# A change to a kernel

A Trainium2 kernel in raw Bass. Each change is traced through the code before it is run; then its result is given, and at the end why.

## The inputs

From the reference program:

~~~python
D_MODEL = 2048
BATCH = 1
SEQ = 256
DEPTH = 2
N_A_LAYERS = DEPTH // 2
N_B_LAYERS = DEPTH - N_A_LAYERS
SSM_WIDTH = D_MODEL // 2
SSM_GROUP = 16
SSM_GROUPS = SSM_WIDTH // SSM_GROUP
SSM_STATE = 64
DT_MIN = 0.001
DT_MAX = 0.1
N_HEADS = 16
HEAD_DIM = 128
N_KV_HEADS = 4
HEADS_PER_KV = N_HEADS // N_KV_HEADS
ATTN_WIDTH = N_HEADS * HEAD_DIM
KV_WIDTH = N_KV_HEADS * HEAD_DIM
N_BRANCH = 3
CMP_BLOCK = 32
CMP_STRIDE = 16
SEL_BLOCK = 64
N_SELECT = 16
WINDOW = 512
Q_BLOCK = 64
B_IN_WIDTH = ATTN_WIDTH * (1 + N_BRANCH) + N_BRANCH * N_HEADS
LN_EPS = 1e-5
DEEPNORM_ALPHA = (2 * DEPTH) ** 0.25
DEEPNORM_BETA = (8 * DEPTH) ** -0.25
MASK_VALUE = -1e30
FORCE_SCORE = 1e6
DEPTH_2 = 1
DIFF_WIDTH = D_MODEL // 2
SB_WIDTH = D_MODEL - DIFF_WIDTH
DIFF_QK_DIM = 64
DIFF_V_DIM = 2 * DIFF_QK_DIM
DIFF_HEADS = DIFF_WIDTH // DIFF_V_DIM
SB_HEAD_DIM = 128
SB_HEADS = SB_WIDTH // SB_HEAD_DIM
D_FF = 4 * D_MODEL
ROPE_THETA = 500000.0
ROPE_FRACTION_DEN = 4
BLOCK_Q = 128
def setup_inputs(seed=0):
    out = dict(first_inputs(seed))
    for name, value in second_inputs(seed + 1).items():
        if name != "x":
            out[name + "_2"] = value
    return out
def setup_inputs(seed=0):
    import zlib
    import numpy as np
    out = dict(_drawn_inputs(seed))
    spreads = {}
    factors = {'a_lam_re': 64.0,
     'a_b_re': 3.596,
     'a_b_im': 3.661,
     'a_c_re': 3.674,
     'a_c_im': 3.496,
     'a_b_glu': 38.178,
     'cmp_pos_k': 61.542,
     'cmp_pos_v': 8.0,
     'lambda_q1_2': 8.0,
     'lambda_k1_2': 8.0}
    for name, (base, spread) in spreads.items():
        noise = np.random.default_rng([zlib.crc32(name.encode()), seed]).standard_normal(out[name].shape)
        drawn = base * np.exp(spread * noise) if base else spread * noise
        out[name] = jnp.asarray(drawn.astype(out[name].dtype))
    for name, factor in factors.items():
        out[name] = (out[name] * factor).astype(out[name].dtype)
    return out
~~~

## The kernel

This version passes the check below. Parts that the changes do not touch are left out, as marked.

~~~python
import math
import numpy as np
import concourse.bass as bass
from concourse import mybir
F32 = mybir.dt.float32
F32R = mybir.dt.float32r
ALU = mybir.AluOpType
ACT = mybir.ActivationFunctionType
AX_X = mybir.AxisListType.X
P = 128
TOK = 256
NT = TOK // P
DM = 2048
KT = DM // P
COLS = 512
# ... lines 16 to 21 left out
PH, NB = 4, TOK // 4
QST = NST // 4
HEADS, KVH, HD = 16, 4, 128
NCMP, CSTRIDE, CBLOCK = 15, 16, 32
# ... lines 26 to 32 left out
PI_A = 6.28125
PI_B = float(np.float32(TWO_PI - PI_A - (TWO_PI - PI_A) % (2.0 ** -20)))
PI_C = float(np.float32(TWO_PI - PI_A - PI_B))
NEG, BIG = -1e30, 3e38
# ... lines 37 to 43 stand in the diff
G_BOUT, G_QKV, G_WOUT, G_MLP = 32, 36, 48, 52
N_UNITS = 82
LAST_ROOT, LAST_TILE = 6, 3
OUT_ORDER = ([(c, k) for c in range(2) for k in range(6)] + [(c, k) for k in (6, 7) for c in range(2)]
# ... lines 48 to 52 left out
ROTARY_AT = [(1, 6), (1, 7), (2, 1), (2, 3), (7, 3), (7, 7), (8, 3), (8, 5)]
PARTNER = [(r + 8) % 16 if r < 16 else r for r in range(32)]
PORTIONS = [(0, 0, 4), (0, 4, 4), (1, 0, 2), (1, 2, 2), (1, 4, 4), (0, 8, 4), (1, 8, 4), (0, 12, 4), (1, 12, 4)]
class Steps:
    def __init__(self, eng, sem):
        self.eng, self.sem, self.base, self.n = eng, sem, 0, 0
    def inc(self, ins):
        ins.then_inc(self.sem, 1)
        self.n += 1
        return self.base + self.n
    def wait(self, value=None):
        self.eng.wait_ge(self.sem, self.base + self.n if value is None else value)
    def link(self, ins):
        self.inc(ins)
        self.wait()
_CONST = {}
_at = 0
for _name, _width in [("ident", P), ("steps", 16), ("causal", 3 * P), ("strict", P), ("later", P), ("ones", P),
                      ("cos", TOK), ("sin", TOK), ("cmp_bias", NT * 16), ("cmp_valid", NT * 16)]:
# ... lines 72 to 78 left out
        at, width = _CONST[name]
        c[:, at:at + width] = value.reshape(P, width)
    row, col = np.arange(P)[:, None], np.arange(P)[None, :]
# ... lines 82 to 103 left out
def build(nc, ins, out):
# ... lines 105 to 110 left out
    def sem(name):
        return ctx.enter_context(nc.semaphore(name))
    K1 = 1024
    RAW = at("raw", [P, SLOTS, 2, COLS], F32, base)
# ... lines 115 to 118 left out
    X = at("x_rows", [P, NT, DM], F32, base + 96 * K1)
# ... lines 120 to 132 left out
    END = 207 * K1 + 500
# ... lines 134 to 136 left out
    PT = small("param_cols", [P, 2, P])
    TMP = small("transposed_tmp", [P, 2, 2, TOK])
    def const(name):
        a, w = _CONST[name]
        return CST[:, a:a + w]
    ID = const("ident")
# ... lines 143 to 149 left out
    TINY = small("tiny", [P, 2])
    MS = small("mean_squares", [P, 8])
    HNC = small("head_gains", [P, 2])
    ssm = region(157 * K1, END)
    UT = ssm("u_cols", [P, CB, PH, NB])
    YT = ssm("y_cols", [P, CB, TOK])
# ... lines 156 to 160 left out
    KD = ssm("tap_blocks", [P, 2, 3, P])
# ... lines 162 to 167 left out
    UP = [at(f"u_phases{i}", [P, QST, NB], F32, placed["y_cols"] + (4 + 2 * i) * K1) for i in range(2)]
# ... lines 169 to 174 left out
    core = region(112 * K1, 144 * K1)
    BT = core("b_rows", [P, QST, 2, P])
    BU = core("block_inputs", [P, 2, QST, NB])
    T1 = core("products_a", [P, 2, QST * NB])
    T2 = core("products_b", [P, 2, QST * NB])
# ... lines 180 to 190 stand in the diff
    KVS = comp("kv_sums", [P, 10, COLS])
    KVC = at("kv_cmp", [P, 2, 2, CSTRIDE, TOK // CSTRIDE, 2, KVH], F32R, base + 112 * K1)
    GB = comp("gain_bias_half", [P, 2, DM // 2])
    HS = comp("cmp_rows", [P, 2, P])
    HC = comp("cmp_hidden", [P, 2, 16, KVH])
    W2 = comp("cmp_w2", [P, 2, HD])
    nsa = region(kv_end, END)
    OB = nsa("branch_out", [P, 3, NT, COLS])
    ZB = nsa("z_tmp", [P, NT, COLS])
# ... lines 200 to 212 stand in the diff
           at("gate_w_low", [P, KT, GATES], F32R, base + kv_end + 6 * K1)]
    HN = at("normed_rows", [P, NT, DM], F32, base + 173 * K1)
    GB2 = at("gain_bias", [P, 2, DM], F32, base + 181 * K1)
    SQR = at("row_squares_out", [P, COLS], F32, base + 203 * K1)
    att = region(157 * K1, END)
    DQ = att("diff_q_cols", [P, 4, TOK])
    DK = att("diff_k_halves", [P, 2, 4, TOK])
    DV = att("diff_v_rows", [P, NT, COLS])
    SQ = att("sb_q_cols", [P, 4, TOK])
    SK = att("sb_k_cols", [P, 4, TOK])
    SV = att("sb_v_rows", [P, NT, COLS])
# ... lines 224 to 230 left out
    SM = att("head_small", [P, 2, 24])
    RR = att("root_columns", [P, TOK])
    KR = att("diff_k_cols", [P, 4, TOK])
# ... lines 234 to 240 left out
    ACC = [ctx.enter_context(nc.psum_tensor(f"acc{i}", [P, NT, COLS], F32)) for i in range(2)]
    BANKS = [ctx.enter_context(nc.psum_tensor(f"banks{i}", [P, 2, COLS], F32)) for i in range(2)]
    BK = [BANKS[i // 2][:, i % 2, :] for i in range(4)]
# ... lines 244 to 249 left out
    act_part = sem("act_part")
# ... lines 251 to 277 left out
    comp_full, comp_act, comp_dve = sem("comp_full"), sem("comp_act"), sem("comp_dve")
    gate_split, gate_full, gate_tanh = sem("gate_split"), sem("gate_full"), sem("gate_tanh")
    gw_in = sem("gw_in")
    s_full, nm_ready, p_ready = sem("s_full"), sem("nm_ready"), sem("p_ready")
    t_full, pt_ready, o_full, o_read = sem("t_full"), sem("pt_ready"), sem("o_full"), sem("o_read")
# ... lines 283 to 306 left out
    C_FILL, Q_FILL = 0, 2
# ... lines 308 to 321 left out
    def _(sp):
        def slot(unit, s, src, view=None):
# ... lines 324 to 327 left out
            dst = RAW[:, s, :, :] if view is None else view
            sp.dma_start(dst, src).then_inc(raw_in[s], 16)
        def unit_wide(unit, w, col0, row0=0):
# ... lines 331 to 350 left out
        def u_phases(q):
# ... lines 352 to 356 left out
            for k in range(PH):
                for s4 in range(4):
                    dst = UP[q % 2].rearrange("p (b s) n -> p b s n", b=2)[32 * k:32 * k + 32, :, s4, :]
                    sp.dma_start(dst, UT[32 * s4:32 * s4 + 32, 2 * q:2 * q + 2, PH - 1 - k, :]).then_inc(u_in[q - 1], 16)
# ... lines 361 to 374 left out
        for u, c in enumerate(KV_COL):
# ... lines 376 to 378 left out
            for s in range(SLOTS):
                w1 = ins["cmp_w1_k" if s < 4 else "cmp_w1_v"]
                src = w1[bass.ds(1024 * (s % 4), 1024), :].rearrange("(i d) e -> d i e", d=HD)
# ... lines 382 to 407 left out
    def _(pe):
        def tick(tau, s, mode, pair, kt, start, stop, xh, xl):
            k = s % SPLIT
            pe.wait_ge(lo_ready, tau + 1)
            for j in range(2):
                first, last = start and j == 0, stop and j == 1
                for n, (xa, wa) in enumerate(((xh, WH), (xh, WL), (xl, WH))):
# ... lines 415 to 418 left out
                    else:
                        for m in range(4):
                            ins_ = nc.tensor.matmul(ACC[pair][:, m // 2, (m % 2) * TOK:(m % 2 + 1) * TOK],
                                                    wa[:, k, j, m * P:(m + 1) * P], xa[:, kt + j, :],
                                                    start=first and n == 0 and m % 2 == 0, stop=last and n == 2,
                                                    skip_group_check=True)
            ins_.then_inc(slot_used, 1)
        def gemm(unit, group, mode, xh=XH, xl=XL, ready=None, extras=None, s0=0, s1=SLOTS, kt0=0, parity=None):
# ... lines 427 to 450 left out
        def tile_turn(first, n, rows=0):
# ... lines 452 to 468 left out
        def transposes(first, rows, ready=None, i0=0, i1=8):
# ... lines 470 to 484 left out
        def whole_tick(s):
            pe.wait_ge(raw_in[s], 16)
            pe.wait_ge(tr_tmp, TR_X + s + 1)
            for j in range(2):
                kt = 2 * s + j
                for m in range(4):
                    ins_ = nc.tensor.matmul(ACC[0][:, m // 2, (m % 2) * TOK:(m % 2 + 1) * TOK], RAW[:, s, j, m * P:(m + 1) * P],
                                            XF[kt // 8][:, kt % 8, :], start=kt == 0 and m % 2 == 0, stop=kt == KT - 1,
                                            skip_group_check=True)
# ... lines 494 to 506 left out
        def c_turn(n):
            bank = ring(C_FILL + n)
# ... lines 509 to 519 left out
        def b_turn(q):
            pe.wait_ge(bb_spread, q + 1)
            for n in range(4):
                bank = ring(b_fill(q, n))
# ... lines 524 to 527 left out
        def u_turn():
            bank = ring(u_fill())
# ... lines 530 to 536 left out
        def bu(q):
# ... lines 538 to 542 left out
            for ri in range(2):
                bank = ring(bu_fill(q, ri))
# ... lines 545 to 548 left out
        def taps(q):
            pe.wait_ge(cx_first, q + 1)
            pe.wait_ge(cx_spread, q + 1)
            bank = ring(tap_fill(q))
# ... lines 553 to 660 left out
        pe.wait_ge(comp_dve, 2)
        for kv_ in range(2):
            for s4 in range(4):
                s = 4 * kv_ + s4
                pe.wait_ge(lo_ready, (U_KV + 3) * SLOTS + s + 1)
# ... lines 666 to 696 left out
        pe.wait_ge(comp_dve, 3)
# ... lines 698 to 705 left out
        nc.tensor.transpose(BK[2][:, P:P + 32], PR[0:32, 1, :], ID[0:32, 0:32])
        for t in range(NT):
            ins_ = nc.tensor.transpose(BK[2][:, t * GATES:(t + 1) * GATES], GT[0:GATES, t * P:(t + 1) * P], ID[0:GATES, 0:GATES])
        ins_.then_inc(gate_full, 1)
        def rows_turn(g):
            pe.wait_ge(rows_ready, g + 1)
            for i in range(2):
                for j in range(2):
                    for t in range(NT):
                        h = 2 * i + j
                        ins_ = nc.tensor.transpose(BK[i][:, (j * NT + t) * P:(j * NT + t + 1) * P],
                                                   YB[:, t, h * P:(h + 1) * P], ID)
                ins_.then_inc(tr_full, 1)
        def group(g, more):
            def scores(n):
                if n == 0:
                    pe.wait_ge(acc_free, g * 4 + (G_NSA + 1))
                if n < 2:
# ... lines 724 to 749 stand in the diff
                ins_.then_inc(t_full, 1)
            def values(n):
# ... lines 752 to 763 stand in the diff
                ins_.then_inc(o_full, 1)
            for j in range(3):
                def attend(s, j=j):
                    i = 8 * j + s
                    if 2 <= i < 12:
# ... lines 769 to 775 stand in the diff
                gemm(g * 4 + (U_NSA + 4), g * 4 + (G_NSA + 4), "cols", parity=0)
            if more:
                rows_turn(g)
        for g in range(4):
            group(g, g < 3)
# ... lines 781 to 793 left out
        def root_columns():
            pe.wait_ge(root_diag, 1)
            for t_ in range(NT):
                ins_ = nc.tensor.matmul(BK[3][:, t_ * P:(t_ + 1) * P], const("ones"), RD[:, t_, :], start=True, stop=True)
            ins_.then_inc(root_cols, 1)
        def diff_scores(n):
# ... lines 800 to 808 left out
            for m in range(2):
                for t in range(NT):
                    lo, w = (0, P) if t == 0 else (P, TOK)
# ... lines 812 to 833 left out
        def head_turn(order, turned):
            pe.wait_ge(on_dve, order + 1)
            bank = BK[3] if order % 8 < 4 else BK[2]
# ... lines 837 to 851 left out
        def sb_sums(n):
# ... lines 853 to 857 left out
            nc.tensor.matmul(BK[1][:, P:TOK], const("ones"), c[:, TOK:384], start=False, stop=True,
                             skip_group_check=True).then_inc(sb_summed, 1)
# ... lines 860 to 918 left out
        def wide(unit, free, pairs, ready=None, extras=None):
# ... lines 920 to 956 left out
    def _(act):
# ... lines 958 to 968 left out
        def unit(base_=0, first=None, extras=None, ticks=SLOTS):
            for s in range(ticks):
                high(base_)
                if s == 0 and first is not None:
                    first()
                if extras is not None:
                    extras(s)
# ... lines 976 to 986 left out
        for dst, src in rows:
# ... lines 988 to 1007 left out
        def c_copy(n):
            bank = filled(C_FILL + n)
# ... lines 1010 to 1041 left out
        def b_copy(q):
            for n in range(4):
                bank = filled(b_fill(q, n))
# ... lines 1045 to 1047 left out
        def u_turned():
            bank = filled(u_fill())
            nc.scalar.activation(UP[0][:, :, :].rearrange("p s n -> p (s n)"), bank[:, :], ACT.Copy).then_inc(ring_read, 1)
        def bu_copy(q):
            if q:
                act.wait_ge(inputs_read, q)
            for ri in range(2):
                bank = filled(bu_fill(q, ri))
                nc.scalar.activation(BU[:, ri, :, :].rearrange("p s n -> p (s n)"), bank[:, :], ACT.Copy).then_inc(ring_read, 1)
        def taps_copy(q):
            bank = filled(tap_fill(q))
# ... lines 1059 to 1062 left out
            for s4 in range(4):
                h = slice(32 * s4, 32 * s4 + 32)
                dst = KD.rearrange("p b d c -> p (b d) c")[h, :, 32 * s4:32 * s4 + 32]
# ... lines 1066 to 1073 left out
        def decay(q):
            if q >= 2:
                act.wait_ge(scanned, q - 1)
            nc.scalar.activation(DECAY[:, q % 2, :, 1:NB], SP[:, 6, 8 * q:8 * q + 8].unsqueeze(2).to_broadcast([P, QST, NB - 1]),
                                 ACT.Copy).then_inc(decay_ready, 1)
# ... lines 1079 to 1086 left out
        def z_epilogue(zu):
            for b in range(2):
                if b == 0:
                    done(SLOTS * (zu + 3))
                nc.scalar.activation(ZT[:, 4 * zu + 2 * b:4 * zu + 2 * b + 2, :].rearrange("p m t -> p (m t)"),
                                     ACC[zu][:, b, :], ACT.Tanh, scale=0.5).then_inc(act_part, 1)
# ... lines 1093 to 1095 left out
        def beside(tau):
            if tau == 0:
                params_copy(1, 1)
                act.wait_ge(params_done, 1)
                nc.scalar.activation(SP[:, 0, :], PT[:, 1, 64:96], ACT.Exp).then_inc(tab_act, 1)
# ... lines 1101 to 1103 left out
            if tau == 1:
                act.wait_ge(tab_dve, 1)
                nc.scalar.activation(SP[:, 1, :], SP[:, 3, :], ACT.Exp)
                nc.scalar.activation(SP[:, 6, :], SP[:, 3, :], ACT.Exp, scale=float(PH)).then_inc(tab_act, 1)
            if tau == 2:
                act.wait_ge(tab_dve, 2)
                nc.scalar.activation(SP[:, 4:6, :], SP[:, 4:6, :], ACT.Sin, scale=SINK).then_inc(tab_act, 1)
# ... lines 1111 to 1124 left out
            if tau == 5:
                act.wait_ge(tab_dve, 3)
                nc.scalar.activation(BASE[:, :, :, :], BASE[:, :, :, :], ACT.Sin, scale=SINK).then_inc(tab_act, 1)
# ... lines 1128 to 1195 left out
        for c in range(2):
# ... lines 1197 to 1199 left out
            for m in range(4):
                bias = PT[:, 0, 72 + 4 * c + m:73 + 4 * c + m]
                if c == 0 and m == 0:
                    act.wait_ge(glu_bias, 1)
                nc.scalar.activation(ACC[c][:, m // 2, (m % 2) * TOK:(m % 2 + 1) * TOK], ACC[c][:, m // 2, (m % 2) * TOK:(m % 2 + 1) * TOK],
                                     ACT.Tanh, scale=0.5, bias=bias).then_inc(act_part, 1)
# ... lines 1206 to 1208 left out
        def tile_turned(first, m, row, gain, bias):
# ... lines 1210 to 1213 left out
            for kt in range(k0, k0 + width):
                j = kt - k0
                ins_ = nc.scalar.activation(TMP[:, m % 2, :, :].rearrange("p j t -> p (j t)")[:, j * P:(j + 1) * P],
                                            BK[k0 // 4][:, kt % 4 * P:(kt % 4 + 1) * P], ACT.Identity,
                                            scale=PT[:, row, gain + kt:gain + kt + 1], bias=PT[:, row, bias + kt:bias + kt + 1])
            ins_.then_inc(tr_tmp, 1)
        for m in range(9):
            tile_turned(TR_X1, m, 0, 0, 16)
            if m in (4, 6, 7):
# ... lines 1223 to 1229 stand in the diff
            for k in range(4):
                b, half = divmod(k, 2)
                if k < 3:
                    act.wait_ge(kv_added, 3 * n + k + 1)
                else:
                    act.wait_ge(acc_free, G_KV + n + 1)
                nc.scalar.activation(KVC[:, n, half, :, :, 0, 2 * b:2 * b + 2].rearrange("p i n h -> p h n i"),
                                     KVS[:, 4 * n + k, :].rearrange("p (h n i) -> p h n i", h=2, i=CSTRIDE), ACT.Copy).then_inc(kv_high, 1)
# ... lines 1238 to 1244 stand in the diff
                nc.scalar.activation(KVS[0:8 * NCMP, 8 + kv_, 0:2 * P], BK[kv_][0:8 * NCMP, 0:2 * P], ACT.Copy).then_inc(comp_act, 1)
        def comp_hidden(s):
            if s != 2:
                return
            act.wait_ge(comp_turned, 1)
            for i in range(2):
                nc.scalar.activation(HC[:, i, 0:NCMP, :].rearrange("p n h -> p (n h)"), BK[2][:, 64 * i:64 * i + NCMP * KVH],
                                     ACT.Gelu_apprx_tanh).then_inc(comp_act, 1)
        unit(first=comp_rows, extras=comp_hidden)
        unit(first=lambda: half_copy(U_KV + 4, G_KV + 3, VS[:, 0, :]))
        unit(first=lambda: half_copy(U_KV + 5, G_KV + 4, flat(KW[:, 0:2, :])))
        unit(first=lambda: half_copy(U_KV + 6, G_KV + 5, VW[:, 0, :]))
        act.wait_ge(gate_full, 1)
        nc.scalar.activation(GT[0:GATES, :], BK[3][0:GATES, 0:TOK], ACT.Tanh, scale=0.5).then_inc(gate_tanh, 1)
        def rows_copy(g):
            for i in range(2):
                m = g * 2 + (TR_Y + i)
                act.wait_ge(tr_full, m + 1)
                act.wait_ge(split_done, m - 1)
                nc.scalar.activation(TMP[:, i, :, :], BK[i].rearrange("p (j t) -> p j t", j=2)[:, :, :], ACT.Copy).then_inc(tr_tmp, 1)
        def group(g, more, base_):
            def probs(n):
# ... lines 1267 to 1286 stand in the diff
                act.wait_ge(slot_used, g * 32 + SLOTS * (U_NSA + 2 + j))
                if j:
                    act.wait_ge(z_used, g * 3 + j)
                for t in range(NT):
                    nc.scalar.activation(ZB[:, t, :], ACC[(1 + j) % 2][:, t, :], ACT.Tanh, scale=0.5).then_inc(z_tanh, 1)
# ... lines 1292 to 1307 left out
        def q_epilogue(g):
            act.wait_ge(slot_used, g * 32 + SLOTS * (U_NSA + 5))
            nc.scalar.activation(flat(QT[:, 0:2, :]), ACC[0][:, 0, :], ACT.Copy, scale=HD ** -0.5).then_inc(act_part, 1)
        done(SLOTS * (U_NSA + 1))
        nc.scalar.activation(flat(QT[:, 0:2, :]), ACC[0][:, 0, :], ACT.Copy, scale=HD ** -0.5).then_inc(act_part, 1)
# ... lines 1313 to 1332 left out
        def lambda_powers():
            act.wait_ge(lam_dve, 1)
            nc.scalar.activation(LSM[:, 0:2], LSM[:, 0:2], ACT.Exp).then_inc(lam_act, 1)
        def raw_epilogue(n):
            unit_ = U_QKV + [0, 1, 6, 7][n]
            dst = (DQ, KR)[n % 2]
# ... lines 1339 to 1341 left out
            for b in range(2):
                nc.scalar.activation(flat(dst[:, 2 * b:2 * b + 2, :]), ACC[n % 2][:, b, :], ACT.Copy,
                                     scale=64 ** -0.5 if n % 2 == 0 else 1.0).then_inc(rot_raw, 1)
        def qkv_epilogue(n):
# ... lines 1346 to 1351 left out
            dst = {2: DV[:, 0, :], 5: SV[:, 0, :]}[kind]
# ... lines 1353 to 1363 left out
        def head_copy(kind, order):
            act.wait_ge(tr_full, TR_MIX + order + 1)
            act.wait_ge(split_done, TR_MIX + order - 1)
            nc.scalar.activation(TMP[:, order % 2, 0, :], BK[2 if kind else 3][:, 0:TOK], ACT.Identity, bias=0.0,
                                 scale=HNC[:, kind:kind + 1]).then_inc(tr_tmp, 1)
        def second_stage(kind, j, i):
            for h in range(4):
                n = 4 * j + h
                order = 8 * j + (0 if kind == "diff" else 4) + h
                if kind == "diff":
                    if i == 4 * h:
                        for m in range(2):
                            dst = (P1, P2)[m]
# ... lines 1377 to 1379 left out
                            for t in range(NT):
                                lo, w = (0, P) if t == 0 else (P, TOK)
                                ins_ = nc.scalar.activation(dst[:, n % 2, lo:lo + w], BK[m][:, lo:lo + w], ACT.Exp,
                                                            bias=SM[:, n % 2, 2 * m + t:2 * m + t + 1], scale=-1.0,
                                                            accum_out=SM[:, n % 2, 4 + 2 * m + t:5 + 2 * m + t])
                            ins_.then_inc(a_act, 1)
                    if i == 4 * h + 2:
# ... lines 1387 to 1389 left out
                        nc.scalar.activation(PT2[:, n % 2, :], BK[2][:, 0:384], ACT.Copy).then_inc(b_act, 1)
# ... lines 1391 to 1394 left out
                else:
                    if i == 4 * h:
                        act.wait_ge(sb_abs, n + 1)
                        a = SA[:, n % 2, :]
                        nc.scalar.activation(a, a, ACT.Exp).then_inc(sb_act, 1)
                        act.wait_ge(sb_act, 3 * n + 1)
                        nc.scalar.activation(a, a, ACT.Ln, bias=1.0).then_inc(sb_act, 1)
                    if i == 4 * h + 4:
                        act.wait_ge(f_dve, 2 * n + 2)
                        nc.scalar.activation(SA[:, n % 2, :], SB[:, n % 2, :], ACT.Exp).then_inc(sb_act, 1)
# ... lines 1405 to 1426 left out
        def gained(chunk):
            for i in (2 * chunk, 2 * chunk + 1):
                act.wait_ge(tr_full, TR_H2 + i + 1)
                for j in range(2):
                    kt = 2 * i + j
                    ins_ = nc.scalar.activation(XH[:, kt, :], BK[i % 4][:, j * TOK:(j + 1) * TOK], ACT.Copy,
                                                scale=PT[:, 0, 48 + kt:49 + kt])
# ... lines 1434 to 1487 left out
    def _(v):
        steps = Steps(v, dve_steps)
        seen = [SLOTS]
        V = nc.vector
# ... lines 1492 to 1499 left out
        def unit(base_=0, first=None, extras=None, ticks=SLOTS):
            for s in range(ticks):
                low(base_)
                if s == 0 and first is not None:
                    first()
                if extras is not None:
                    extras(s)
        def flat(x):
            return x.rearrange("p m t -> p (m t)")
        def negated(scores, t, smallest):
            mask = const("causal")[:, 0:P] if t == 0 else const("causal")[:, P:3 * P]
            return V.tensor_tensor_reduce(scores, scores, mask, -1.0, BIG, ALU.add, ALU.min, accum_out=smallest)
# ... lines 1512 to 1517 left out
        def split(high, low_, src, sem_=None):
# ... lines 1519 to 1527 left out
        def split_turned(first, i0=0, i1=8):
# ... lines 1529 to 1646 left out
        both = [P, 2, QST * NB]
# ... lines 1648 to 1708 left out
        def beside(tau):
# ... lines 1710 to 1761 left out
            if tau == 13:
                v.wait_ge(params_done, 2)
                V.tensor_scalar(PT[:, 0, 72:80], PT[:, 0, 72:80], 0.5, None, ALU.mult, ALU.bypass).then_inc(glu_bias, 1)
# ... lines 1765 to 1781 left out
        steps.wait()
        for c in range(2):
            for b in range(2):
# ... lines 1785 to 1798 left out
                src = YT[:, 4 * c + 2 * b:4 * c + 2 * b + 2, :].rearrange("p k (i n) -> p k i n", i=PH)
# ... lines 1800 to 1815 left out
        def chunk_stats(chunk, group):
            v.wait_ge(acc_free, group + 1)
            for t in range(NT):
                steps.inc(V.bn_stats(STATS[:, t, chunk, :], X[:, t, chunk * COLS:(chunk + 1) * COLS]))
        def tile_residual(t, chunk, group, alpha):
            xr = X[:, t, chunk * COLS:(chunk + 1) * COLS]
            ins_ = V.scalar_tensor_tensor(xr, xr, alpha, ACC[group % 2][:, t, :], ALU.mult, ALU.add)
            if t:
                ins_.then_inc(acc_free, 1)
                v.wait_ge(acc_free, group + 1)
# ... lines 1826 to 1829 left out
            V.tensor_scalar(MS[:, t:t + 1], MV[:, t, 1:2], LN_EPS, None, ALU.add, ALU.bypass).then_inc(ms_rows, 1)
        def tile_normed(t, c):
            xr = X[:, t, c * COLS:(c + 1) * COLS]
            V.tensor_scalar(xr, xr, MV[:, t, 0:1], RSTD[:, t:t + 1], ALU.subtract, ALU.mult).then_inc(tile_rows, 1)
# ... lines 1834 to 1844 left out
        def layer_norm(order, group, unit_, first):
            v.wait_ge(tile_full, order + 1)
            tile_residual(0, 3, group, ALPHA)
# ... lines 1848 to 1852 left out
            tile_residual(1, 3, group, ALPHA)
# ... lines 1854 to 1867 left out
                low(0)
            tile_split(first, 8)
        layer_norm(0, G_AOUT + 3, U_KV, TR_X1)
# ... lines 1871 to 1877 stand in the diff
        def kvc_add(n):
            pos = (PT[:, 0, 80:112], PT[:, 1, 96:128])[n]
            v.wait_ge(slot_used, SLOTS * (U_KV + n + 1))
            for k in range(4):
                b, half = divmod(k, 2)
                shift = pos[:, CSTRIDE * half:CSTRIDE * (half + 1)].unsqueeze(1).unsqueeze(1).to_broadcast([P, 2, TOK // CSTRIDE, CSTRIDE])
                V.tensor_tensor(kv_pieces(KVS[:, 4 * n + k, :]), kv_pieces(ACC[(G_KV + n) % 2][:, b, :]), shift,
                                ALU.add).then_inc(kv_added if k < 3 else acc_free, 1)
        def kvc_low(n, k):
            b, half = divmod(k, 2)
# ... lines 1888 to 1890 left out
            else:
                v.wait_ge(acc_free, G_KV + n + 1)
            hi_, lo_ = (KVC[:, n, half, :, :, part_, 2 * b:2 * b + 2].rearrange("p i n h -> p h n i") for part_ in range(2))
            ins_ = V.tensor_tensor(lo_, kv_pieces(KVS[:, 4 * n + k, :]), f32(hi_), ALU.subtract)
            if k == 3:
                ins_.then_inc(comp_dve, 1)
            else:
                steps.inc(ins_)
        def kvc_lows(n):
            return lambda s: kvc_low(n, s - 1) if 1 <= s <= 4 else None
# ... lines 1901 to 1922 stand in the diff
            if i:
                ins_.then_inc(ln_cols, 1)
            else:
                steps.inc(ins_)
        steps.link(V.tensor_scalar(GATE[:, :, :].rearrange("p t n -> p (t n)"), BK[2][:, 0:NT * GATES], 1.0, 0.25, ALU.add, ALU.mult))
        for t in range(NT):
            steps.inc(V.tensor_scalar(GATE[:, t, 0:HEADS], GATE[:, t, 0:HEADS], const("cmp_valid")[:, 16 * t:16 * t + 1],
                                      None, ALU.mult, ALU.bypass))
        steps.wait()
        def rows_split(g):
            for i in range(2):
                v.wait_ge(tr_tmp, g * 2 + (TR_Y + i + 1))
                kt = slice(g * 4 + 2 * i, g * 4 + 2 * i + 2) if isinstance(g, int) else bass.ds(g * 4 + 2 * i, 2)
# ... lines 1936 to 1982 stand in the diff
                    ins_ = V.scalar_tensor_tensor(z_, z_, 1.0, ACC[(1 + j) % 2][:, t, :], ALU.add, ALU.mult)
                    if t:
                        ins_.then_inc(acc_free, 1)
# ... lines 1986 to 1995 left out
                if j == 2:
                    v.wait_ge(z_used, g * 3 + 3)
                    V.tensor_copy(TINY[:, 0:1], TINY[:, 1:2]).then_inc(rows_ready, 1)
# ... lines 1999 to 2016 left out
        def q_epilogue(g, share):
            v.wait_ge(act_part, share)
            v.wait_ge(slot_used, g * 32 + SLOTS * (U_NSA + 5))
            V.tensor_scalar(flat(QT[:, 2:4, :]), ACC[0][:, 1, :], HD ** -0.5, None, ALU.mult, ALU.bypass).then_inc(acc_free, 1)
# ... lines 2021 to 2024 left out
        n0, per = steps.n, GROUP_STEPS
# ... lines 2026 to 2063 left out
        def rotary_tables():
# ... lines 2065 to 2068 left out
            steps.wait()
        def lambda_sums():
            v.wait_ge(lam_in, 64)
            steps.link(V.tensor_tensor(LAM4[:, 0:4:2, :], LAM4[:, 0:4:2, :], LAM4[:, 1:4:2, :], ALU.mult))
            V.tensor_reduce(LSM[:, 0:2], LAM4[:, 0:4:2, :], AX_X, ALU.add).then_inc(lam_dve, 1)
# ... lines 2074 to 2079 left out
        def rotary(n, b):
            d = (DQ, KR)[n % 2][:, 2 * b:2 * b + 2, :]
            wide = [P, 2, TOK]
            v.wait_ge(rot_raw, 2 * n + b + 1)
            steps.link(V.stream_shuffle(flat(RT[:, :, :]), flat(d), PARTNER))
            steps.inc(V.tensor_tensor(RT[:, :, :], RT[:, :, :], const("sin").unsqueeze(1).to_broadcast(wide), ALU.mult))
            steps.link(V.tensor_tensor(d, d, const("cos").unsqueeze(1).to_broadcast(wide), ALU.mult))
            if n % 2:
                for m in range(2):
                    half = slice(64 * m, 64 * m + 64)
                    ins_ = V.tensor_tensor(DK[half, m, 2 * b:2 * b + 2, :], d[half, :, :], RT[half, :, :], ALU.add)
                    if m == 0:
                        steps.inc(ins_)
            else:
                ins_ = V.tensor_tensor(d, d, RT[:, :, :], ALU.add)
            ins_.then_inc(rot_done, 1)
            v.wait_ge(rot_done, 2 * n + b + 1)
        def raw_copied(n):
            v.wait_ge(rot_raw, 2 * n + 2)
            V.tensor_copy(TINY[:, 0:1], TINY[:, 1:2]).then_inc(acc_free, 1)
        def qkv_epilogue(n):
# ... lines 2101 to 2109 left out
            for b in range(2):
                dst = (SQ if kind == 3 else SK)[:, 2 * b:2 * b + 2, :]
# ... lines 2112 to 2136 left out
        def second_stage(kind, j, i):
            for h in range(4):
# ... lines 2139 to 2141 left out
                if kind == "diff":
                    if i == 4 * h:
                        for m in range(2):
                            v.wait_ge(a_full, 2 * n + m + 1)
                            for t in range(NT):
                                lo, w = (0, P) if t == 0 else (P, TOK)
# ... lines 2148 to 2155 left out
                        for t in range(NT):
                            lo, w = (0, P) if t == 0 else (P, TOK)
# ... lines 2158 to 2170 left out
                else:
                    if j and i == 4 * h + 8:
                        mean_square(order)
                    if i == 4 * h:
# ... lines 2175 to 2178 left out
                        V.scalar_tensor_tensor(a, b, 2.0, s_, ALU.mult, ALU.subtract).then_inc(sb_abs, 1)
                        if j and h >= 2:
                            normed(order - 2)
                    if i == 4 * h + 1:
# ... lines 2183 to 2186 left out
                        V.tensor_tensor(diagonal(c), diagonal(c), const("strict").unsqueeze(1).to_broadcast([P, 2, P]),
# ... lines 2188 to 2198 left out
        for n in range(12):
            j, kind = divmod(n, 6)
            def beside(s, n=n, j=j, kind=kind):
# ... lines 2202 to 2209 left out
                        rotary_tables()
                if n == 2 and s == 0:
                    lambda_sums()
                if n == 2 and s == 4:
# ... lines 2214 to 2225 stand in the diff
            if n == 0:
                qkv_epilogue(11)
            for i in (2 * n, 2 * n + 1):
                second_stage("sb", 1, i)
        def gained_left(chunk):
            for i in (2 * chunk, 2 * chunk + 1):
                v.wait_ge(tr_tmp, TR_H2 + i + 1)
                for j in range(2):
                    kt = 2 * i + j
                    ins_ = V.scalar_tensor_tensor(XL[:, kt, :], BK[i % 4][:, j * TOK:(j + 1) * TOK], PT[:, 0, 48 + kt:49 + kt],
                                                  f32(XH[:, kt, :]), ALU.mult, ALU.subtract)
# ... lines 2237 to 2248 left out
        def inverse_mean_squares():
            v.wait_ge(row_squares, 12)
            steps.link(V.tensor_reduce(MS[:, NT:2 * NT], CS[:, :, :], AX_X, ALU.add))
# ... lines 2252 to 2258 left out
        def hidden(q, j):
# ... lines 2260 to 2268 left out
            for b in range(2):
                if b:
                    v.wait_ge(acc_free, q * 8 + (G_MLP + j + 1))
                else:
                    steps.wait()
# ... lines 2274 to 2277 left out
            for b in range(2):
                kt = 4 * j + 2 * b
                v.wait_ge(hid_high, q * 8 + (2 * j + b + 1))
                V.tensor_tensor(flat(HL[:, kt:kt + 2, :]), HID[:, b, :], f32(flat(HH[:, kt:kt + 2, :])), ALU.subtract).then_inc(h_ready, 1)
# ... lines 2282 to 2295 left out
        n0, per = steps.n - QUARTER_STEPS, QUARTER_STEPS
# ... lines 2297 to 2330 left out
    def _(pool):
        GP = nc.gpsimd
        steps = Steps(pool, pool_steps)
        GP.memset(PR[:, 0, :], 0.0).then_inc(pool_steps, 1)
        pool.wait_ge(pool_steps, 1)
        tiles = lambda w: w.rearrange("(k p) -> k p", p=P)
# ... lines 2337 to 2341 left out
        for dst, src in rows:
            pool.dma_start(dst, src).then_inc(params_in, 16)
# ... lines 2344 to 2354 left out
        def gains(dst, name, layer, cols):
            src = ins[name][layer] if layer is not None else ins[name]
# ... lines 2357 to 2361 left out
        for half in range(2):
# ... lines 2363 to 2374 left out
            for n in range(4):
                t, part_ = n % 2, slice(n // 2 * COLS, (n // 2 + 1) * COLS)
                xr = X[:, t, half * DM // 2 + n // 2 * COLS:half * DM // 2 + (n // 2 + 1) * COLS]
                pool.wait_ge(slot_used, U_KV * SLOTS + 3 + 16 * half + 4 * n)
                steps.link(GP.tensor_tensor(xr, xr, GB[:, 0, part_], ALU.mult))
                pool.wait_ge(slot_used, U_KV * SLOTS + 5 + 16 * half + 4 * n)
# ... lines 2381 to 2387 left out
        pool.wait_ge(comp_dve, 3)
        pool.dma_start(GW[:, :, :], B_IN[:, ZW * 4:ZW * 4 + GATES].rearrange("(k p) n -> p k n", p=P)).then_inc(gw_in, 16)
        pool.wait_ge(tr_full, TR_Y + 8)
        pool.wait_ge(o_read, 40)
# ... lines 2392 to 2449 left out
~~~

## The check

Each version is built for the chip and then run in the instruction-level simulator with its race detector on. The run must end, and the outputs must be finite and agree with the reference within bounds. A version can fail by a data race, a semaphore race, a deadlock, NaN or inf, wrong values, a read of memory that it has not written, or a refusal by the build. The simulator fills memory that was never written with NaN and refuses most reads of bytes that still belong to an earlier tile. The race detector takes semaphore waits and drains, with what follows from them, as order. Queue order serves between TensorE's matmuls and transposes, except in the row-tile case below; on another engine it does not order a compute instruction's write after an earlier compute instruction's read, whatever the distance. It also counts as data races, when nothing orders them, two engines on one PSUM bank and 32-partition quadrant, reads included; two matmuls from different row tiles of one tiling mode into one bank and quadrant; and two Pool instructions in which different Q7 cores both read or both write the same 16 partitions, the cores being counted from each operand's start partition. A wait on an engine's compute instruction covers its earlier compute instructions. Most reads of SBUF or PSUM bytes last written under another tensor's name are refused, padding included.

## Change 1, to the kernel above

~~~diff
--- before.py
+++ after.py
@@ -37,7 +37,7 @@
 LN_EPS, NORM_EPS = 1e-5, 1e-6
 LAM_INIT = 0.8 - 0.6 * math.exp(-0.3 * 0)
 PARAM_DMAS = 7
-GROUP_STEPS, QUARTER_STEPS = 63, 8
+GROUP_STEPS, QUARTER_STEPS = 61, 8
 U_AIN, U_GLU, U_AOUT, U_KV, U_NSA = 0, 4, 5, 7, 14
 U_BOUT, U_QKV, U_WOUT, U_MLP = 30, 34, 46, 50
 G_AIN, G_GLU, G_AOUT, G_KV, G_NSA = 0, 4, 6, 10, 16
@@ -180,11 +180,11 @@
     BB = core("b_powers", [P, 2, QST, PH, 2, 16])
     CC = core("c_compact", [P, 2, NST, 16])
     kv = region(157 * K1, END)
-    KS = kv("k_slc_cols", [P, KVH, TOK])
+    KCS = kv("k_cmp_slc_cols", [P, KVH, 16 + TOK])
+    KC, KS = KCS[:, :, 0:16], KCS[:, :, 16:]
     KW = kv("k_win_cols", [P, KVH, TOK])
     VS = kv("v_slc_rows", [P, NT, COLS])
     VW = kv("v_win_rows", [P, NT, COLS])
-    KC = kv("k_cmp_cols", [P, 16, KVH])
     VC = kv("v_cmp_rows", [P, KVH, HD])
     kv_end = (157 + 16) * K1 + 256 + 2048
     comp = region(kv_end, END)
@@ -200,13 +200,13 @@
     QT = nsa("q_cols", [P, 4, TOK])
     PB_ = nsa("probs", [P, 2, 384])
     PTB = nsa("probs_cols", [P, 2, 384])
-    CP = nsa("cmp_probs", [P, 2, 4, 16])
+    CP = nsa("cmp_probs", [P, 2, 4, 32])
     GATE = nsa("gates", [P, NT, GATES])
     NM = nsa("neg_max", [P, 2, 8])
     RS = nsa("row_sum", [P, 2, 8])
     OS = nsa("out_scale", [P, 2, 8])
     YB = OB[:, 0, :, :]
-    PTC = nsa("cmp_probs_cols", [P, 2, COLS])
+    PTC = nsa("cmp_probs_cols", [P, 2, 4, P])
     GT = at("gate_cols", [P, TOK], F32, placed["probs"])
     GW = at("gate_w", [P, KT, GATES], F32, base + kv_end)
     GWS = [at("gate_w_high", [P, KT, GATES], F32R, base + kv_end + 3 * K1),
@@ -724,26 +724,19 @@
                     pe.wait_ge(tr_tmp, g * 2 + (TR_Y - 1 + n))
                 if n >= 2:
                     pe.wait_ge(p_ready, g * 10 + (n - 1))
-                bank = BK[n % 2]
-                if n < 2:
-                    for h in range(4):
-                        ins_ = nc.tensor.matmul(bank[:, h * 16:(h + 1) * 16], QT[:, h, n * P:(n + 1) * P],
-                                                KC[:, :, g:g + 1].rearrange("p n o -> p (n o)"), start=True, stop=True)
-                else:
-                    h, keys = (n - 2) % 4, KS if n < 6 else KW
-                    for t in range(NT):
-                        lo, w = (0, P) if t == 0 else (P, TOK)
-                        ins_ = nc.tensor.matmul(bank[:, lo:lo + w], QT[:, h, t * P:(t + 1) * P],
-                                                keys[:, g:g + 1, 0:w].rearrange("p o k -> p (o k)"),
-                                                start=t == 0, stop=t == NT - 1, skip_group_check=True)
+                h, keys, more_ = (n, KCS, 16) if n < 4 else (n - 6, KW, 0)
+                for t in range(NT):
+                    lo, w = (0, P + more_) if t == 0 else (P + more_, TOK + more_)
+                    ins_ = nc.tensor.matmul(BK[n % 2][:, lo:lo + w], QT[:, h, t * P:(t + 1) * P],
+                                            keys[:, g:g + 1, 0:w].rearrange("p o k -> p (o k)"),
+                                            start=t == 0, stop=t == NT - 1, skip_group_check=True)
                 ins_.then_inc(s_full, 1)
             def turn(n):
                 pe.wait_ge(p_ready, g * 10 + (n + 1))
                 if n:
                     pe.wait_ge(pt_ready, g * 10 + n)
-                if n < 2:
-                    for h in range(4):
-                        ins_ = nc.tensor.transpose(BK[2][0:16, h * P:(h + 1) * P], CP[:, n, h, :], ID)
+                if n in (4, 5):
+                    ins_ = nc.tensor.transpose(BK[2][:, 0:P], CP[:, n - 4, :, :].rearrange("p h n -> p (h n)"), ID)
                 else:
                     for b in range(3):
                         ins_ = nc.tensor.transpose(BK[2][:, b * P:(b + 1) * P], PB_[:, n % 2, b * P:(b + 1) * P], ID)
@@ -752,12 +745,12 @@
                 pe.wait_ge(pt_ready, g * 10 + (n + 1))
                 if n:
                     pe.wait_ge(o_read, g * 10 + n)
-                if n < 2:
+                if n in (4, 5):
                     for h in range(4):
-                        ins_ = nc.tensor.matmul(BK[3][:, h * P:(h + 1) * P], PTC[:, n % 2, h * P:(h + 1) * P],
+                        ins_ = nc.tensor.matmul(BK[3][:, h * P:(h + 1) * P], PTC[:, n - 4, h, :],
                                                 VC[:, g:g + 1, :].rearrange("p o d -> p (o d)"), start=True, stop=True)
                 else:
-                    v = VS if n < 6 else VW
+                    v = VS if n < 4 else VW
                     for b, (t, k) in enumerate(((0, 0), (1, 0), (1, 1))):
                         ins_ = nc.tensor.matmul(BK[3][:, t * P:(t + 1) * P], PTB[:, n % 2, b * P:(b + 1) * P],
                                                 v[:, k, g * HD:(g + 1) * HD], start=b < 2, stop=b != 1)
@@ -769,7 +762,7 @@
                         values(i - 2)
                     if 1 <= i < 11:
                         turn(i - 1)
-                    if i < 10:
+                    if i < 4 or 6 <= i < 10:
                         scores(i)
                 gemm(g * 4 + (U_NSA + 1 + j), g * 4 + (G_NSA + 1 + j), "rows", extras=attend, parity=1 + j)
             if more:
@@ -1223,7 +1216,10 @@
                 high(0)
         def half_copy(unit_, group, dst, scale=1.0):
             done(SLOTS * (unit_ + 1))
-            nc.scalar.activation(dst, ACC[group % 2][:, 0, :], ACT.Copy, scale=scale).then_inc(act_part, 1)
+            src = ACC[group % 2][:, 0, :]
+            if dst.ndim == 3:
+                src = src.rearrange("p (m t) -> p m t", t=TOK)
+            nc.scalar.activation(dst, src, ACT.Copy, scale=scale).then_inc(act_part, 1)
         def flat(x):
             return x.rearrange("p m t -> p (m t)")
         def kvc_high(n):
@@ -1238,7 +1234,7 @@
         unit(ticks=SLOTS - 3)
         unit(first=lambda: kvc_high(0))
         unit(first=lambda: kvc_high(1))
-        unit(first=lambda: half_copy(U_KV + 2, G_KV + 2, flat(KS[:, 0:2, :])))
+        unit(first=lambda: half_copy(U_KV + 2, G_KV + 2, KS[:, 0:2, :]))
         def comp_rows():
             done(SLOTS * (U_KV + 4))
             for kv_ in range(2):
@@ -1267,20 +1263,25 @@
                 act.wait_ge(nm_ready, g * 10 + (n + 1))
                 if n >= 2:
                     act.wait_ge(t_full, g * 10 + (n - 1))
-                if n < 2:
-                    nc.scalar.activation(CP[:, n, :, :], CP[:, n, :, :], ACT.Exp).then_inc(p_ready, 1)
+                if n in (4, 5):
+                    nc.scalar.activation(CP[:, n - 4, :, 0:16], CP[:, n - 4, :, 0:16], ACT.Exp).then_inc(p_ready, 1)
                     return
+                more_ = 16 if n < 4 else 0
                 for t in range(NT):
                     lo, w = (0, P) if t == 0 else (P, TOK)
-                    ins_ = nc.scalar.activation(PB_[:, n % 2, lo:lo + w], BK[n % 2][:, lo:lo + w], ACT.Exp,
+                    at_ = lo + more_ * (t + 1)
+                    ins_ = nc.scalar.activation(PB_[:, n % 2, lo:lo + w], BK[n % 2][:, at_:at_ + w], ACT.Exp,
                                                 bias=NM[:, n % 2, t:t + 1], scale=-1.0, accum_out=RS[:, n % 2, t:t + 1])
                 ins_.then_inc(p_ready, 1)
             def turned_probs(n):
                 act.wait_ge(t_full, g * 10 + (n + 1))
                 if n >= 2:
                     act.wait_ge(o_full, g * 10 + (n - 1))
-                if n < 2:
-                    nc.scalar.activation(PTC[0:16, n, :], BK[2][0:16, :], ACT.Copy).then_inc(pt_ready, 1)
+                if n in (4, 5):
+                    for h in range(4):
+                        own = slice(32 * h, 32 * h + 32)
+                        ins_ = nc.scalar.activation(PTC[own, n - 4, h, :], BK[2][own, 0:P], ACT.Copy)
+                    ins_.then_inc(pt_ready, 1)
                 else:
                     nc.scalar.activation(PTB[:, n % 2, :], BK[2][:, 0:384], ACT.Copy).then_inc(pt_ready, 1)
             def z_tanh_(j):
@@ -1871,7 +1872,10 @@
         def half_copy(unit_, group, dst, scale=1.0):
             part()
             v.wait_ge(slot_used, SLOTS * (unit_ + 1))
-            ins_ = V.tensor_scalar(dst, ACC[group % 2][:, 1, :], scale, None, ALU.mult, ALU.bypass)
+            src = ACC[group % 2][:, 1, :]
+            if dst.ndim == 3:
+                src = src.rearrange("p (m t) -> p m t", t=TOK)
+            ins_ = V.tensor_scalar(dst, src, scale, None, ALU.mult, ALU.bypass)
             ins_.then_inc(acc_free, 1)
         def kv_pieces(x):
             return x.rearrange("p (h n i) -> p h n i", h=2, i=CSTRIDE)
@@ -1901,22 +1905,28 @@
         unit(ticks=SLOTS - 3)
         unit(first=lambda: kvc_add(0), extras=kvc_lows(0))
         unit(first=lambda: kvc_add(1), extras=kvc_lows(1))
-        unit(first=lambda: half_copy(U_KV + 2, G_KV + 2, flat(KS[:, 2:4, :])))
+        unit(first=lambda: half_copy(U_KV + 2, G_KV + 2, KS[:, 2:4, :]))
         unit()
         unit(first=lambda: half_copy(U_KV + 4, G_KV + 3, VS[:, 1, :]))
-        steps.inc(V.memset(KC[:, NCMP:16, :], 0.0))
+        steps.inc(V.memset(KC[:, :, NCMP:16], 0.0))
         steps.inc(V.memset(VC[:, :, :], 0.0))
         steps.wait()
         v.wait_ge(comp_full, 1)
-        steps.inc(V.tensor_copy(KC[:, 0:NCMP, :].rearrange("p n h -> p (n h)"), BK[0][:, 0:NCMP * KVH]))
-        V.tensor_copy(VC[0:NCMP, :, :].rearrange("p h d -> p (h d)"), BK[1][0:NCMP, :]).then_inc(comp_dve, 1)
+        steps.inc(V.tensor_copy(KC[:, :, 0:NCMP], BK[0][:, 0:NCMP * KVH].rearrange("p (n h) -> p h n", h=KVH)))
+        for r in range(4):
+            ins_ = V.tensor_copy(VC[32 * r:32 * r + NCMP, :, :].rearrange("p h d -> p (h d)"), BK[1][0:NCMP, :])
+            if r == 3:
+                ins_.then_inc(comp_dve, 1)
+            else:
+                steps.inc(ins_)
         unit(first=lambda: half_copy(U_KV + 5, G_KV + 4, flat(KW[:, 2:4, :])))
         v.wait_ge(natural_done, 1)
         v.wait_ge(gw_in, 16)
         steps.link(V.tensor_copy(GWS[0][:, :, :], GW[:, :, :]))
         V.tensor_tensor(GWS[1][:, :, :], GW[:, :, :], f32(GWS[0][:, :, :]), ALU.subtract).then_inc(gate_split, 1)
         unit(first=lambda: half_copy(U_KV + 6, G_KV + 5, VW[:, 1, :]))
-        steps.inc(V.memset(PTC[:, :, :], 0.0))
+        steps.inc(V.memset(CP[:, :, :, :], 0.0))
+        steps.inc(V.memset(PTC[:, :, :, :], 0.0))
         v.wait_ge(gate_full, 2)
         for i in range(2):
             ins_ = V.tensor_tensor(PT[:, 1, 16 * i:16 * i + 16], BK[2][:, P + 16 * i:P + 16 * i + 16], PT[:, 0, 32:48], ALU.mult)
@@ -1936,47 +1946,53 @@
                 split(HH[:, kt, :], HL[:, kt, :], TMP[:, i, :, :])
         def group(g, more, base_):
             def maxima(n):
-                v.wait_ge(s_full, g * 10 + (n + 1))
-                if n < 2:
-                    c = CP[:, n, :, :]
-                    bias = const("cmp_bias")[:, 16 * n:16 * n + 16].unsqueeze(1).to_broadcast([P, 4, 16])
-                    steps.link(V.tensor_tensor(c, BK[n][:, 0:64].rearrange("p (h n) -> p h n", h=4), bias, ALU.add))
-                    steps.link(V.tensor_reduce(NM[:, n, 0:4], c, AX_X, ALU.max))
-                    V.tensor_tensor(c, c, NM[:, n, 0:4].unsqueeze(2).to_broadcast([P, 4, 16]), ALU.subtract).then_inc(nm_ready, 1)
+                if n in (4, 5):
+                    c = CP[:, n - 4, :, 0:16]
+                    if n == 4:
+                        steps.wait()
+                    steps.link(V.tensor_reduce(NM[:, n % 2, 0:4], c, AX_X, ALU.max))
+                    V.tensor_tensor(c, c, NM[:, n % 2, 0:4].unsqueeze(2).to_broadcast([P, 4, 16]), ALU.subtract).then_inc(nm_ready, 1)
                     return
-                steps.inc(V.tensor_copy(TINY[:, 0:1], TINY[:, 1:2]))
+                v.wait_ge(s_full, g * 8 + ((n if n < 4 else n - 2) + 1))
+                more_ = 16 if n < 4 else 0
+                if more_:
+                    blocks = BK[n % 2][:, 0:2 * (P + 16)].rearrange("p (t k) -> p t k", t=NT)[:, :, 0:16]
+                    steps.inc(V.tensor_tensor(CP[:, :, n, 0:16], blocks, const("cmp_bias").rearrange("p (t k) -> p t k", t=NT), ALU.add))
+                else:
+                    steps.inc(V.tensor_copy(TINY[:, 0:1], TINY[:, 1:2]))
                 for t in range(NT):
                     lo, w = (0, P) if t == 0 else (P, TOK)
-                    ins_ = negated(BK[n % 2][:, lo:lo + w], t, NM[:, n % 2, t:t + 1])
+                    at_ = lo + more_ * (t + 1)
+                    ins_ = negated(BK[n % 2][:, at_:at_ + w], t, NM[:, n % 2, t:t + 1])
                     if t:
                         ins_.then_inc(nm_ready, 1)
                     else:
                         steps.inc(ins_)
             def scales(n):
                 v.wait_ge(p_ready, g * 10 + (n + 1))
-                w = 4 if n < 2 else 2
+                w = 4 if n in (4, 5) else 2
                 rs, os = RS[:, n % 2, 0:w], OS[:, n % 2, 0:w]
-                if n < 2:
-                    steps.link(V.tensor_reduce(rs, CP[:, n, :, :], AX_X, ALU.add))
-                    gate = GATE[:, n, bass.ds(g * 4, 4)]
+                if n in (4, 5):
+                    steps.link(V.tensor_reduce(rs, CP[:, n - 4, :, 0:16], AX_X, ALU.add))
+                    gate = GATE[:, n - 4, bass.ds(g * 4, 4)]
                 else:
-                    branch, h = (1 if n < 6 else 2), (n - 2) % 4
+                    branch, h = (1, n) if n < 4 else (2, n - 6)
                     gate = GATE[:, :, bass.ds(g * 4 + (branch * HEADS + h), 1)].rearrange("p t o -> p (t o)")
                 steps.link(V.reciprocal(rs, rs))
                 steps.inc(V.tensor_tensor(os, rs, gate, ALU.mult))
             def outputs(n):
                 steps.wait()
                 v.wait_ge(o_full, g * 10 + (n + 1))
-                for m in range(4 if n < 2 else 2):
-                    branch, t, h = (0, n, m) if n < 2 else (1 if n < 6 else 2, m, (n - 2) % 4)
+                for m in range(4 if n in (4, 5) else 2):
+                    branch, t, h = (0, n - 4, m) if n in (4, 5) else (1, m, n) if n < 4 else (2, m, n - 6)
                     ins_ = V.tensor_scalar(OB[:, branch, t, h * HD:(h + 1) * HD], BK[3][:, m * P:(m + 1) * P],
                                            OS[:, n % 2, m:m + 1], None, ALU.mult, ALU.bypass)
-                    if m == (3 if n < 2 else 1):
+                    if m == (3 if n in (4, 5) else 1):
                         ins_.then_inc(o_read, 1)
                     else:
                         steps.inc(ins_)
             def z_epilogue(j):
-                v.wait_ge(o_read, g * 10 + (2, 6, 10)[j])
+                v.wait_ge(o_read, g * 10 + (6, 4, 10)[j])
                 for t in range(NT):
                     v.wait_ge(z_tanh, g * 6 + (2 * j + t + 1))
                     z_ = ZB[:, t, :]
@@ -2214,12 +2230,12 @@
                     lambdas()
                 if s == 1 and kind in (1, 2):
                     raw_copied(2 * j + kind - 1)
-                if (n, s) in ROTARY_AT:
-                    rotary(*divmod(ROTARY_AT.index((n, s)), 2))
                 if kind >= 3:
                     second_stage("diff", j, 8 * (kind - 3) + s)
                 elif j:
                     second_stage("sb", j - 1, 8 * kind + s)
+                if (n, s) in ROTARY_AT:
+                    rotary(*divmod(ROTARY_AT.index((n, s)), 2))
             unit(first=(lambda n=n: qkv_epilogue(n - 1)) if n else None, extras=beside, ticks=SLOTS if n else SLOTS - 3)
         for n in range(12):
             low(0)
~~~

### Trace

1. Hunks in order.
- `GROUP_STEPS` 63 to 61.
- `KC` and `KS` become views of `KCS` [P,4,272].
- `CP` widens to [P,2,4,32]; `PTC` becomes [P,2,4,P].
- PE `scores`: n 0..3 use `KCS` with 16 extra columns, n 6..9 use `KW`, banks `BK[n%2]`, semaphore `s_full`. `turn` and `values` move the compressed case to n 4,5 (`BK[2]`, `BK[3]`). `attend` skips scores 4 and 5.
- ACT `half_copy` takes a 3-D dst; `probs` reads shifted columns; `turned_probs` makes four quadrant copies.
- DVE `half_copy` likewise; `KC` is copied transposed; `VC` is written four times; `CP` gets a memset.
- DVE `maxima`, `scales`, `outputs` are renumbered; the `z_epilogue` waits become (6,4,10).
- `rotary` moves after `second_stage`.

2. Does 61 match? Old `steps` increments per group:
- `maxima` 2·2+8·2=20.
- `scales` 2·3+8·2=22.
- `outputs` 2·3+8·1=14.
- Total 56; the other 7 of 63 lie in unprinted lines.

New `maxima`: n 4,5 link once each, the others twice, so 2+16=18. `scales` and `outputs` keep their counts. 54+7=61, which agrees.

3. `s_full` and the score banks. Scores are issued for i in 0..3 and 6..9, eight per group. The DVE waits `g * 8 + ((n if n < 4 else n - 2) + 1)`. For g=0: n=0 needs 1, n=3 needs 4, n=6 needs 5, n=9 needs 8. For g=3, n=9: 32, the total. Bank reuse: `scores(6)` waits `p_ready` ≥ 5, meaning `probs(4)` is done, which covers `probs(2)`, the last reader of `BK[0]`. `scores(7)` needs 6 and covers `probs(3)` on `BK[1]`. The DVE add from `blocks` precedes `negated`, whose `nm_ready` gates `probs(n)`, so that read is covered as well. The waits before `scores(0)` and `scores(1)` are only partly printed.

4. Score layout. t=0 writes columns 0:144 (16 compressed, 128 keys). t=1 writes 144:416 with w=272. 416 ≤ 512, inside one bank. With `start=t == 0` the bank's bits are cleared once and t=1 overwrites disjoint columns. `blocks` views 0:288 as two rows of 144, giving 0:16 and 144:160. `at_` is 0+16=16 (16:144) and 128+32=160 (160:416). For window heads `more_`=0 gives 0:128 and 128:384. Indices line up.

5. `CP` within a group. `maxima(n<4)` writes `CP[:, :, n, 0:16]` with `steps.inc`. `maxima(4)` starts with `steps.wait()`, covering all four. `maxima(5)` follows the link inside `maxima(4)`. Is the write to `NM[:, 0, 0:4]` ordered after `probs(2)` read `NM[:, 0, t]`? No `s_full` wait stands there now. `scales(2)` waits `p_ready` ≥ 3. The DVE tick schedule is left out. If it lags as the PE does (scales one or two ticks behind), `scales(2)` precedes `maxima(4)` or shares tick 4 with it. The order inside a tick is unprinted, so this stays open. The same holds for `maxima(5)` against `probs(3)`.

6. `CP` across groups. Group g reads `CP[:, 1]` in `turn(5)` on the PE, in `probs(5)` and in `scales(5)`. `maxima(0)` of g+1 waits `s_full` from a later matmul. A wait on an engine's compute instruction covers its earlier compute instructions, so `turn(5)` is covered. `probs(5)` is covered through `scores(7)` waiting `p_ready` ≥ 6. `scales(5)` ends in linked steps. Columns 16:32 are written only by the new memset, which `steps.wait()` after the `GATE` scaling covers. That memset sits after the `half_copy` of `VW`, beside the `PTC` memset. `CP` lies above `probs_cols` in `nsa`. The waits that free the aliased `comp` bytes are partly unprinted.

7. Transpose and `PTC`. `CP[:, n-4]` flattens to [128,128], and its transpose puts head h's 16 probabilities on partitions 32h..32h+15 and zeros on 32h+16..31. ACT copies quadrant h into `PTC[own, n-4, h, :]`, with input and output starting at 0/32/64/96 alike. Other quadrants of slot h keep the memset zeros. `values` contracts 128 partitions against `VC`, which holds 15 rows at each 32r and zeros elsewhere. Block 15 meets a zero `KC` column and a zero `VC` row. Overwrite of `PTC` in g+1: `turned_probs(4)` waits `o_full` ≥ 10(g+1)+3, later than group g's `values(5)`. `BK[2]` reuse is held by `pt_ready` ≥ g·10+n in `turn`.

8. `VC` copies. `BK[1][0:NCMP]` to partitions 32r..32r+14: 15 partitions, each start a multiple of 32, one PSUM input, fp32. The Trainium skill's "VectorE: DVE Perf Modes" page limits differing start partitions for two SBUF inputs, which a one-input copy lacks. It models input and output start quadrants separately, so such a shift is a form the engine runs. The memsets come first through `steps.wait()`. `comp_dve` still rises once, on r=3, covering the `KC` copy and r=0..2. The PE waits `comp_dve` ≥ 3 before the groups.

9. `KCS` writers. Columns 0:15 come from the copy, 15:16 from the memset, 16:272 from the two `half_copy` calls, all under `k_cmp_slc_cols`. The DVE memset of `KC[:, :, 15:16]` is disjoint from the ACT write to `KS[:, 0:2]`. Bytes: 4·272·4=4352, equal to 4096+256, so `kv_end` holds: 4352+4096·3+2048=18688=16·1024+256+2048.

10. `nsa` space. Base 175·1024+256=179456; limit 207·1024+500=212468; room 33012. Sizes: `OB` 12288, `ZB` 4096, `QT` 4096, `PB_` 3072, `PTB` 3072, `CP` 1024, `GATE` 2·48·4=384, three of 64=192, `PTC` 4096. The sum is 32320, leaving 692. The old sum was 31808. Alignment in `region` is left out; only `NM`, `RS` and `OS` are below 128 bytes, so padding to 128 would add 192.

11. `z_epilogue`. j=0 is the compressed branch, finished at `outputs(5)`, `o_read`=6. j=1 is finished at `outputs(3)`=4, j=2 at 10. `o_read` is the DVE's own semaphore, so `z_epilogue(0)` must be issued after `outputs(5)`. `values(5)` is issued at i=7, the last tick of gemm j=0. `z_tanh_(0)` waits `slot_used` ≥ `SLOTS * (U_NSA + 2)`, the end of that gemm, so the epilogue falls in the next unit. `outputs(5)` falls at tick 7 or 8. `first` runs before `extras(0)`, so an epilogue issued as `first` with outputs lagging to tick 8 would wait on itself. The placing lines are left out. The printed `v.wait_ge(z_used, g * 3 + 3)` and ACT's `z_tanh` handshake suggest placement by tick.

12. `rotary` move. Ticks (1,6), (1,7), (2,1), (2,3) have j=0, kind<3, with no `second_stage` call, so nothing changes. At (7,3), (7,7), (8,3), (8,5) it now follows `second_stage("sb", 0, …)`. It writes `RT`, `DQ`/`KR` and `DK`, which the printed sb lines do not touch. It ends in `v.wait_ge(rot_done, …)`. Its wait `rot_raw` comes later in the queue, so sb increments arrive earlier and no printed cycle arises.

13. Weighing. The counts, indices, banks, names and space close on printed lines. Two points rest on the unprinted DVE schedule: a possible race on `NM` (step 5) and a possible self-wait in `z_epilogue(0)` (step 11). Neither follows from a printed line. The riskiest new access is `maxima(4)` reading `CP` and rewriting `NM`. `if n == 4: steps.wait()` closes the `CP` read, and `v.wait_ge(p_ready, …)` in `scales(2)` closes the `NM` write if it is issued first. The version is expected to pass.

Verdict before the run: it passes the check (chance of passing: 62 in 100).

### Result

The version passed the check. It also gave the right result on a Trainium2 chip.

## Why change 1 passed

A near version failed with a data race:

~~~text
PsumBankConflict: PSUM bank conflict (core 0): PE WRITE(banks1) and the earlier PE WRITE(banks1) both use PSUM bank 7, partitions 0-31, and nothing orders them: the earlier instruction is PE instruction #3043 and engine PE is only synchronized with PE instructions through #3030. PSUM collision: two Tensor Engine matmuls from different row tiles (stationary operands at SBUF partitions 0 and 32, tiling mode 32x128) write the same PSUM bank quadrant (partitions 0-127 and 0-127) without ordering. The PE array runs different row tiles of one tiling mode concurrently; on trn2 this is NRT error 1004 (PSUM_COLLISION) at 4 or more fp32 columns per matmul and silently wrong sums at 1-2 columns.
[cut]
~~~

From that version to this one:

~~~diff
--- before.py
+++ after.py
@@ -207,5 +207,5 @@
     OS = nsa("out_scale", [P, 2, 8])
     YB = OB[:, 0, :, :]
-    PTC = nsa("cmp_probs_cols", [P, 2, P])
+    PTC = nsa("cmp_probs_cols", [P, 2, 4, P])
     GT = at("gate_cols", [P, TOK], F32, placed["probs"])
     GW = at("gate_w", [P, KT, GATES], F32, base + kv_end)
@@ -748,7 +748,6 @@
                 if n in (4, 5):
                     for h in range(4):
-                        own = slice(32 * h, 32 * h + 32)
-                        ins_ = nc.tensor.matmul(BK[3][:, h * P:(h + 1) * P], PTC[own, n - 4, :],
-                                                VC[own, g:g + 1, :].rearrange("p o d -> p (o d)"), start=True, stop=True)
+                        ins_ = nc.tensor.matmul(BK[3][:, h * P:(h + 1) * P], PTC[:, n - 4, h, :],
+                                                VC[:, g:g + 1, :].rearrange("p o d -> p (o d)"), start=True, stop=True)
                 else:
                     v = VS if n < 4 else VW
@@ -1280,5 +1279,8 @@
                     act.wait_ge(o_full, g * 10 + (n - 1))
                 if n in (4, 5):
-                    nc.scalar.activation(PTC[:, n - 4, :], BK[2][:, 0:P], ACT.Copy).then_inc(pt_ready, 1)
+                    for h in range(4):
+                        own = slice(32 * h, 32 * h + 32)
+                        ins_ = nc.scalar.activation(PTC[own, n - 4, h, :], BK[2][own, 0:P], ACT.Copy)
+                    ins_.then_inc(pt_ready, 1)
                 else:
                     nc.scalar.activation(PTB[:, n % 2, :], BK[2][:, 0:384], ACT.Copy).then_inc(pt_ready, 1)
@@ -1925,4 +1927,5 @@
         unit(first=lambda: half_copy(U_KV + 6, G_KV + 5, VW[:, 1, :]))
         steps.inc(V.memset(CP[:, :, :, :], 0.0))
+        steps.inc(V.memset(PTC[:, :, :, :], 0.0))
         v.wait_ge(gate_full, 2)
         for i in range(2):
~~~

The weakest place was `values` at n 4 and 5, where four matmuls write columns `h * P:(h + 1) * P` of one bank, `BK[3]`. The near version fed them `PTC[own, n - 4, :]` and `VC[own, ...]` with `own = slice(32 * h, 32 * h + 32)`. Each head then became its own 32-row tile. The message names stationary operands at partitions 0 and 32, which are h=0 and h=1, both writing partitions 0-127 of bank 7 in `banks1`, which is likely `BK[3]`. The rule comes from the message and from the Trainium skill's "PSUM — Partial Sum Buffer": different row tiles must not write one bank at once, and software must order them. The two sources agree.

This version passes `PTC[:, n - 4, h, :]` and `VC[:, g:g + 1, :]`. All four matmuls span 128 partitions from partition 0 and use one tile, so TensorE queue order suffices.

The full contraction stays correct because ACT writes only `PTC[own, n - 4, h, :]`, and `V.memset(PTC[:, :, :, :], 0.0)` leaves the other three quadrants of slot h at zero. Those zeros cancel the other copies of `VC`. The chip run also gave the right result.

The trace in hindsight. Step 7 carried the case: quadrant copies into a zeroed `PTC` and a 128-partition contraction. It checked the values, but it never asked whether the four writes into `BK[3]` came from one row tile, which is the point the near version broke. Two overstate. Step 6 says that `scales(5)` ends in linked steps, yet its last step is a plain `steps.inc`; the `CP` read is in its first, linked reduce, so the order holds. Step 13 says that counts, banks and space close on printed lines, which steps 2, 3 and 10 contradict. The pass settles the doubts of step 5 (`NM` rewritten after `probs(2)`) and step 11 (self-wait in `z_epilogue(0)`); both rested on the left-out DVE schedule. Steps 2, 3, 6 and 10 also leaned on left-out lines: the 7 unprinted increments, the waits before the first scores, the release of the aliased `comp` bytes, and the alignment in `region`.

To carry over. When several heads are packed into 32-partition quadrants and their matmuls write one PSUM bank, check each stationary operand's start partition and row count: slices at different quadrants are different row tiles, and where they write the same bank and quadrant in one tiling mode they need a wait or an explicit drain between them, or separate banks. A full 128-partition contraction avoids the collision, but its sums are right only if the unused quadrants of one operand hold zeros, and the simulator refuses the read unless those bytes were written under the same tensor name before it.
